# New PSUM column layout for the attention score tiles of the differential and grouped-query units, with the matching score matmuls, maxima and exponentials

A Trainium2 kernel in raw Bass, reviewed for correctness before it was run.

## The reference

~~~python
import math
import jax, jax.numpy as jnp
from jax import lax
import numpy as np
D_MODEL = 2048
BATCH = 1
SEQ = 128
DEPTH = 1
DEC_BATCH = 1
DEC_SEQ = 512
PAST_LEN = 128
GRID_W = 64
HEAD_DIM = 128
N_DIFF_HEADS = 8
DIFF_QK_DIM = HEAD_DIM // 2
N_GQA_HEADS = 8
N_GQA_KV_HEADS = 2
GQA_GROUP = N_GQA_HEADS // N_GQA_KV_HEADS
MIX_WIDTH = (N_DIFF_HEADS + N_GQA_HEADS) * HEAD_DIM
DIFF_QK_W = N_DIFF_HEADS * 2 * DIFF_QK_DIM
DIFF_V_W = N_DIFF_HEADS * HEAD_DIM
GQA_Q_W = N_GQA_HEADS * HEAD_DIM
GQA_KV_W = N_GQA_KV_HEADS * HEAD_DIM
IN_PROJ_W = 2 * DIFF_QK_W + DIFF_V_W + GQA_Q_W + 2 * GQA_KV_W
N_EXPERTS = 16
CAPACITY_FACTOR = 2
D_EXPERT = D_MODEL // 2
Q_BLOCK = 128
ROPE_THETA = 10000.0
NORM_EPS = 1e-6
N_MOD = 6
kernel_name = "hybrid_diff_gqa_ec_diffusion_step"
def lambda_init(layer_idx):
    return 0.8 - 0.6 * math.exp(-0.3 * layer_idx)
def rmsnorm(x, g):
    xf = x.astype(jnp.float32)
    y = xf * lax.rsqrt(jnp.mean(xf * xf, axis=-1, keepdims=True) + NORM_EPS)
    return (y * g.astype(jnp.float32)).astype(x.dtype)
def axial_rope_tables(n, dim, dtype):
    t = jnp.arange(n, dtype=jnp.int32)
    row = (t // GRID_W).astype(jnp.float32)
    col = (t % GRID_W).astype(jnp.float32)
    sec = dim // 2
    inv = ROPE_THETA ** (-jnp.arange(0, sec, 2, dtype=jnp.float32) / sec)
    ang = jnp.stack([row[:, None] * inv, col[:, None] * inv], axis=1)
    ang = jnp.concatenate([ang, ang], axis=-1).reshape(n, dim)
    return jnp.cos(ang).astype(dtype), jnp.sin(ang).astype(dtype)
def apply_rope(x, cos, sin):
    shp = x.shape
    dim = shp[-1]
    xs = x.reshape(shp[:-1] + (2, 2, dim // 4))
    rot = jnp.concatenate([-xs[..., 1:, :], xs[..., :1, :]], axis=-2).reshape(shp)
    bshape = (1, shp[1]) + (1,) * (x.ndim - 3) + (dim,)
    return x * cos.reshape(bshape) + rot * sin.reshape(bshape)
def _to_blocks(q):
    b, n = q.shape[:2]
    q = q.reshape((b, n // Q_BLOCK, Q_BLOCK) + q.shape[2:])
    return jnp.moveaxis(q, 1, 0)
def _from_blocks(o):
    o = jnp.moveaxis(o, 0, 1)
    return o.reshape((o.shape[0], -1) + o.shape[3:])
def diff_attention(q1, q2, k1, k2, v, lam):
    scale = DIFF_QK_DIM ** -0.5
    def block(qs):
        qb1, qb2 = qs
        a1 = jax.nn.softmax(jnp.einsum('bqhd,bkhd->bhqk', qb1, k1).astype(jnp.float32) * scale, axis=-1)
        a2 = jax.nn.softmax(jnp.einsum('bqhd,bkhd->bhqk', qb2, k2).astype(jnp.float32) * scale, axis=-1)
        a = (a1 - lam * a2).astype(v.dtype)
        return jnp.einsum('bhqk,bkhd->bqhd', a, v)
    return _from_blocks(lax.map(block, (_to_blocks(q1), _to_blocks(q2))))
def gqa_attention(q, k, v):
    b, n = q.shape[:2]
    scale = HEAD_DIM ** -0.5
    q = q.reshape(b, n, N_GQA_KV_HEADS, GQA_GROUP, HEAD_DIM)
    def block(qb):
        s = jnp.einsum('bqgrd,bkgd->bgrqk', qb, k).astype(jnp.float32) * scale
        p = jax.nn.softmax(s, axis=-1).astype(v.dtype)
        o = jnp.einsum('bgrqk,bkgd->bqgrd', p, v)
        return o.reshape(o.shape[0], o.shape[1], N_GQA_HEADS, HEAD_DIM)
    return _from_blocks(lax.map(block, _to_blocks(q)))
def ec_moe(h, w_router, w_gate, w_up, w_down):
    b, n, d = h.shape
    cap = CAPACITY_FACTOR * n // N_EXPERTS
    logits = jnp.einsum('bnd,de->bne', h, w_router).astype(jnp.float32)
    aff = jax.nn.softmax(logits, axis=-1)
    gate, idx = lax.top_k(jnp.swapaxes(aff, 1, 2), cap)
    xs = jax.vmap(lambda hb, ib: hb[ib])(h, idx)
    hid = jax.nn.silu(jnp.einsum('becd,edf->becf', xs, w_gate)) * jnp.einsum('becd,edf->becf', xs, w_up)
    out = jnp.einsum('becf,efd->becd', hid, w_down) * gate[..., None].astype(h.dtype)
    return jax.vmap(lambda ob, ib: jnp.zeros((n, d), h.dtype).at[ib.reshape(-1)].add(ob.reshape(-1, d)))(out, idx)
def trunk_layer(x, mod, rope, ctx_kv, lam_init, norm1_g, norm2_g, w_in, w_out, lq1, lk1, lq2, lk2,
                subln_g, qn_g, kn_g, w_router, w_gate, w_up, w_down):
    b, n, _ = x.shape
    sh1, sc1, g1, sh2, sc2, g2 = jnp.split(mod[:, None, :].astype(x.dtype), N_MOD, axis=-1)
    h = rmsnorm(x, norm1_g) * (1 + sc1) + sh1
    p = jnp.einsum('bnd,de->bne', h, w_in)
    splits = [DIFF_QK_W, 2 * DIFF_QK_W, 2 * DIFF_QK_W + DIFF_V_W, 2 * DIFF_QK_W + DIFF_V_W + GQA_Q_W,
              2 * DIFF_QK_W + DIFF_V_W + GQA_Q_W + GQA_KV_W]
    dq, dk, dv, gq, gk, gv = jnp.split(p, splits, axis=-1)
    dq = dq.reshape(b, n, N_DIFF_HEADS, 2, DIFF_QK_DIM)
    dk = dk.reshape(b, n, N_DIFF_HEADS, 2, DIFF_QK_DIM)
    dv = dv.reshape(b, n, N_DIFF_HEADS, HEAD_DIM)
    gq = rmsnorm(gq.reshape(b, n, N_GQA_HEADS, HEAD_DIM), qn_g)
    gk = rmsnorm(gk.reshape(b, n, N_GQA_KV_HEADS, HEAD_DIM), kn_g)
    gv = gv.reshape(b, n, N_GQA_KV_HEADS, HEAD_DIM)
    own_kv = (dk, dv, gk, gv)
    if rope is None:
        dk_all, dv_all, gk_all, gv_all = dk, dv, gk, gv
    else:
        dcos, dsin, gcos, gsin = rope
        dq = apply_rope(dq, dcos, dsin)
        gq = apply_rope(gq, gcos, gsin)
        ck_d, cv_d, ck_g, cv_g = ctx_kv
        dk_all = jnp.concatenate([ck_d.astype(x.dtype), apply_rope(dk, dcos, dsin)], axis=1)
        dv_all = jnp.concatenate([cv_d.astype(x.dtype), dv], axis=1)
        gk_all = jnp.concatenate([ck_g.astype(x.dtype), apply_rope(gk, gcos, gsin)], axis=1)
        gv_all = jnp.concatenate([cv_g.astype(x.dtype), gv], axis=1)
    lam = (jnp.exp(jnp.sum(lq1.astype(jnp.float32) * lk1.astype(jnp.float32)))
           - jnp.exp(jnp.sum(lq2.astype(jnp.float32) * lk2.astype(jnp.float32))) + lam_init)
    o_d = diff_attention(dq[..., 0, :], dq[..., 1, :], dk_all[..., 0, :], dk_all[..., 1, :], dv_all, lam)
    o_d = rmsnorm(o_d, subln_g) * (1.0 - lam_init)
    o_g = gqa_attention(gq, gk_all, gv_all)
    o = jnp.concatenate([o_d.reshape(b, n, DIFF_V_W), o_g.reshape(b, n, GQA_Q_W)], axis=-1)
    x = x + g1 * jnp.einsum('bne,ed->bnd', o, w_out)
    h2 = rmsnorm(x, norm2_g) * (1 + sc2) + sh2
    x = x + g2 * ec_moe(h2, w_router, w_gate, w_up, w_down)
    return x, own_kv
def setup_inputs(seed: int = 0) -> dict:
    key = jax.random.key(seed)
    ks = jax.random.split(key, 32)
    f32 = jnp.float32
    nrm = lambda k, shape, s: jax.random.normal(k, shape, f32) * s
    return {
        "x_prompt": nrm(ks[0], (BATCH, SEQ, D_MODEL), 1.0),
        "x_sample": nrm(ks[1], (DEC_BATCH, DEC_SEQ, D_MODEL), 1.0),
        "c": nrm(ks[2], (DEC_BATCH, D_MODEL), 1.0),
        "cache_diff_k": nrm(ks[3], (DEC_BATCH, DEPTH, PAST_LEN, N_DIFF_HEADS, 2, DIFF_QK_DIM), 1.0),
        "cache_diff_v": nrm(ks[4], (DEC_BATCH, DEPTH, PAST_LEN, N_DIFF_HEADS, HEAD_DIM), 1.0),
        "cache_gqa_k": nrm(ks[5], (DEC_BATCH, DEPTH, PAST_LEN, N_GQA_KV_HEADS, HEAD_DIM), 1.0),
        "cache_gqa_v": nrm(ks[6], (DEC_BATCH, DEPTH, PAST_LEN, N_GQA_KV_HEADS, HEAD_DIM), 1.0),
        "c_ctx": nrm(ks[7], (D_MODEL,), 1.0),
        "norm1_g": 1.0 + nrm(ks[8], (DEPTH, D_MODEL), 0.02),
        "norm2_g": 1.0 + nrm(ks[9], (DEPTH, D_MODEL), 0.02),
        "w_mod": nrm(ks[10], (DEPTH, D_MODEL, N_MOD * D_MODEL), 0.5 * D_MODEL ** -0.5),
        "b_mod": nrm(ks[11], (DEPTH, N_MOD * D_MODEL), 0.02),
        "w_in": nrm(ks[12], (DEPTH, D_MODEL, IN_PROJ_W), D_MODEL ** -0.5),
        "w_out": nrm(ks[13], (DEPTH, MIX_WIDTH, D_MODEL), MIX_WIDTH ** -0.5),
        "diff_lambda_q1": nrm(ks[14], (DEPTH, DIFF_QK_DIM), 0.1),
        "diff_lambda_k1": nrm(ks[15], (DEPTH, DIFF_QK_DIM), 0.1),
        "diff_lambda_q2": nrm(ks[16], (DEPTH, DIFF_QK_DIM), 0.1),
        "diff_lambda_k2": nrm(ks[17], (DEPTH, DIFF_QK_DIM), 0.1),
        "diff_subln_g": 1.0 + nrm(ks[18], (DEPTH, HEAD_DIM), 0.02),
        "gqa_q_norm_g": 1.0 + nrm(ks[19], (DEPTH, HEAD_DIM), 0.02),
        "gqa_k_norm_g": 1.0 + nrm(ks[20], (DEPTH, HEAD_DIM), 0.02),
        "w_router": nrm(ks[21], (DEPTH, D_MODEL, N_EXPERTS), D_MODEL ** -0.5),
        "w_expert_gate": nrm(ks[22], (DEPTH, N_EXPERTS, D_MODEL, D_EXPERT), D_MODEL ** -0.5),
        "w_expert_up": nrm(ks[23], (DEPTH, N_EXPERTS, D_MODEL, D_EXPERT), D_MODEL ** -0.5),
        "w_expert_down": nrm(ks[24], (DEPTH, N_EXPERTS, D_EXPERT, D_MODEL), D_EXPERT ** -0.5),
        "final_norm_g": 1.0 + nrm(ks[25], (D_MODEL,), 0.02),
    }
def reference(x_prompt, x_sample, c, cache_diff_k, cache_diff_v, cache_gqa_k, cache_gqa_v, c_ctx,
              norm1_g, norm2_g, w_mod, b_mod, w_in, w_out, diff_lambda_q1, diff_lambda_k1,
              diff_lambda_q2, diff_lambda_k2, diff_subln_g, gqa_q_norm_g, gqa_k_norm_g, w_router,
              w_expert_gate, w_expert_up, w_expert_down, final_norm_g):
    n_lat = x_sample.shape[1]
    dcos, dsin = axial_rope_tables(n_lat, DIFF_QK_DIM, x_sample.dtype)
    gcos, gsin = axial_rope_tables(n_lat, HEAD_DIM, x_sample.dtype)
    rope = (dcos, dsin, gcos, gsin)
    c_ctx_b = jnp.broadcast_to(c_ctx[None, :], (x_prompt.shape[0], D_MODEL))
    xp, xs = x_prompt, x_sample
    new_dk, new_dv, new_gk, new_gv = [], [], [], []
    for l in range(DEPTH):
        lam_init = lambda_init(l)
        lw = (norm1_g[l], norm2_g[l], w_in[l], w_out[l], diff_lambda_q1[l], diff_lambda_k1[l],
              diff_lambda_q2[l], diff_lambda_k2[l], diff_subln_g[l], gqa_q_norm_g[l], gqa_k_norm_g[l],
              w_router[l], w_expert_gate[l], w_expert_up[l], w_expert_down[l])
        mod_ctx = jnp.einsum('bd,de->be', jax.nn.silu(c_ctx_b), w_mod[l]) + b_mod[l]
        mod_lat = jnp.einsum('bd,de->be', jax.nn.silu(c), w_mod[l]) + b_mod[l]
        xp, (dk, dv, gk, gv) = trunk_layer(xp, mod_ctx, None, None, lam_init, *lw)
        new_dk.append(dk)
        new_dv.append(dv)
        new_gk.append(gk)
        new_gv.append(gv)
        ctx_kv = (cache_diff_k[:, l], cache_diff_v[:, l], cache_gqa_k[:, l], cache_gqa_v[:, l])
        xs, _ = trunk_layer(xs, mod_lat, rope, ctx_kv, lam_init, *lw)
    y_prompt = rmsnorm(xp, final_norm_g)
    y_sample = rmsnorm(xs, final_norm_g)
    return (y_prompt, y_sample, jnp.stack(new_dk, axis=1), jnp.stack(new_dv, axis=1),
            jnp.stack(new_gk, axis=1), jnp.stack(new_gv, axis=1))
_drawn_inputs = setup_inputs
def setup_inputs(seed=0):
    import zlib
    import numpy as np
    out = dict(_drawn_inputs(seed))
    spreads = {}
    factors = {'cache_gqa_k': 8.0,
     'cache_gqa_v': 7.903,
     'norm1_g': 2.94,
     'norm2_g': 8.0,
     'diff_lambda_q1': 8.0,
     'diff_lambda_k1': 4.031,
     'diff_lambda_q2': 3.84,
     'diff_subln_g': 8.0,
     'gqa_q_norm_g': 8.0,
     'gqa_k_norm_g': 2.973,
     'final_norm_g': 7.308,
     'cache_diff_k': 8.0,
     'cache_diff_v': 8.0}
    for name, (base, spread) in spreads.items():
        noise = np.random.default_rng([zlib.crc32(name.encode()), seed]).standard_normal(out[name].shape)
        drawn = base * np.exp(spread * noise) if base else spread * noise
        out[name] = __import__('jax').numpy.asarray(drawn.astype(out[name].dtype))
    for name, factor in factors.items():
        out[name] = (out[name] * factor).astype(out[name].dtype)
    return out
~~~

## The kernel before

This version passed the check below.

Parts that the change does not touch are left out, as marked.

~~~python
import math
from contextlib import ExitStack
import numpy as np
import concourse.bass as bass
from concourse import mybir
from concourse.alu_op_type import AluOpType as ALU
F32 = mybir.dt.float32
F32R = mybir.dt.float32r
BF16 = mybir.dt.bfloat16
U32 = mybir.dt.uint32
ACT = mybir.ActivationFunctionType
AX = mybir.AxisListType.X
P = 128
D = 2048
KC = D // P
LAT, CTX = 512, 128
TOK = LAT + CTX
NT = TOK // P
TL = LAT // P
PAST = 128
NB = 512
HD = 128
DH, GH, KVH = 8, 8, 2
HEADS = DH + GH
GRP = GH // KVH
PROJ = 4608
VW = DH * HD + KVH * HD
NE = 16
DE = 1024
CL, CX = 2 * LAT // NE, 2 * CTX // NE
CAP = CL + CX
EPS = 1e-6
LAM_INIT = 0.8 - 0.6 * math.exp(-0.3 * 0)
GRID_W = 64
DQ = HD // 2
SLOT = 2048
HALF = 1024
RING_A, RING_B, RING_M, RING_O = 4, 2, 2, 4
PLACES = 8
HI_B = 3
HI_D = 3
RING_E = 12
XCH = 24
CXP = 32
ROW_PAD = 16
ORDER = [8, 2, 3, 4, 0, 1, 6, 7, 5]
ROWS_BLOCKS = [b for b in ORDER if b not in (4, 5)]
NORM_BLOCKS = [b for b in ORDER if b >= 6]
KEY_BLOCKS = (8, 2, 3)
HALVES = 8 * len(ORDER)
GROUPS = ["A0", "A1", "A2", "A3", 2, 3, 4]
N_MODA = 2 * KC
N_MAC = 2 * KC
N_PAIRED = N_MODA + N_MAC
MACS_AT = [(14,), (0, 4, 6, 8, 10, 12, 14), tuple(range(0, 16, 2)), tuple(range(2, 16, 2)), tuple(range(0, 16, 2)), (0,)]     + [()] * 3
PAIRS_AT = [()] * 5 + [(6, 9, 12, 15), (2, 6, 10, 14), (), ()]
assert sum(map(len, MACS_AT)) == N_MAC and 2 * sum(map(len, PAIRS_AT)) == 3 * KC - N_MAC
LATE_AT = {1: 3, 2: 3, 3: 3, 4: 3, 5: 3, 6: 1, 7: 2, 8: 2, 9: 3, 10: 3, 11: 3, 12: 3,
           13: 3, 14: 3, 15: 2, 16: 2, 17: 3, 18: 3, 19: 3, 20: 3, 21: 3, 22: 3, 23: 2, 24: 2}
LATE_SUM_AT = {7: 0, 13: 1, 19: 2, 25: 3}
assert sum(LATE_AT.values()) == 4 * KC
def make_units():
    diff = [(t, j) for t in range(TL) for j in range(DH)]
    gqa = [(t, DH + j) for t in range(TL) for j in range(DH)]
    diff.insert(10, (TL, 0))
    diff.insert(20, (TL, 4))
    gqa.insert(15, (TL, DH))
    gqa.insert(25, (TL, DH + 4))
    return [x for pair in zip(diff, gqa) for x in pair]
SEQ = make_units()
UNITS = len(SEQ)
AT = {(t, j + i): u for u, (t, j) in enumerate(SEQ) for i in range(4 if t == TL else 1)}
assert len(AT) == NT * HEADS and all((j < DH) == (u % 2 == 0) for (_, j), u in AT.items())
TURNED = [2, 0, 3, 1]
HI_AT = [10, 11, *range(10), *range(12, 16)]
SAME_BEFORE = [sum((j < DH) == (SEQ[u][1] < DH) for _, j in SEQ[:u]) for u in range(UNITS)]
TAILS = [sum(t < TL and j < DH for t, j in SEQ[:u + 1]) for u in range(UNITS)]
NORMED = sorted(((t, r) for t in range(NT) for r in range(2)), key=lambda x: AT[x[0], 4 * x[1] + 3])
def last_of(t, r):
    return AT[t, 4 * r + 3]
def make_turns():
    want = []
    for t in range(NT):
        want += [(last_of(t, r) + (5 if r < 2 else 3), t, r) for r in range(4)]
    at, after = {}, []
    for u, t, r in sorted(want):
        while u in at:
            u += 1
        if u < UNITS:
            at[u] = (t, r)
        else:
            after.append((t, r))
    return at, after
OT_AT, OT_AFTER = make_turns()
OT_LIST = [OT_AT[u] for u in sorted(OT_AT)] + OT_AFTER
# ... lines 96 to 100 left out
def make_steps():
# ... lines 102 to 123 left out
    n, later, c = N_PAIRED, [], N_MODA
    for o, b in enumerate(ORDER):
        for k in range(12 if o == 0 else 0, KC):
            steps.append(("projk", b, k))
# ... lines 128 to 149 left out
            if o > 0 and ORDER[o - 1] in ROWS_BLOCKS and k >= 6 and k % 2 == 0:
                steps.append(("rows", ORDER[o - 1], (k - 6) // 2))
            if k % 2 == 1:
                u = 8 * o + k // 2
# ... lines 154 to 167 left out
STEPS = make_steps()
# ... lines 169 to 174 left out
LOADS = make_loads()
XP = [s for s in STEPS if s[0] in ("cvec", "vectors", "bmod", "paired", "cache", "x", "rows", "cols")]
# ... lines 177 to 182 left out
XP_TOTAL = len(XP)
ROPED = [(b, t) for b in ROWS_BLOCKS for t in range(NT) if b >= 6 or t < TL]
def proj_count(b, t):
    return ORDER.index(b) * NT + t + 1
def build(nc, a, rope, outs):
# ... lines 188 to 191 left out
    with ctx:
        def sb(name, shape, dt=F32):
            return ctx.enter_context(nc.sbuf_tensor(name, shape, dt))
        def sem(name):
            return ctx.enter_context(nc.semaphore(name))
        acc_d = nc.dram_tensor("acc_d", [TOK, D], F32, kind="Internal").ap()
        x1_d = nc.dram_tensor("x1_d", [TOK, D], F32, kind="Internal").ap()
        rstd_d = nc.dram_tensor("rstd_d", [TOK, ROW_PAD], F32, kind="Internal").ap()
        gv_d = nc.dram_tensor("gv_d", [TOK, KVH * HD], F32, kind="Internal").ap()
        dv_d = nc.dram_tensor("dv_d", [TOK, NB], F32, kind="Internal").ap()
        mod_d = nc.dram_tensor("mod_d", [2, 2, D], F32, kind="Internal").ap()
# ... lines 203 to 209 left out
        END = B0 + 6016
        M0 = Q0 + DH * TOK
        def rounded_views(stage, runs):
            views, at_word = {}, 0
            with ExitStack() as laid:
                for name, offset, count, words in sorted(runs, key=lambda r: r[1]):
                    if offset > at_word:
                        laid.enter_context(nc.sbuf_tensor(f"{stage}_below_{name}", [P, offset - at_word], F32R))
                    views[name] = [laid.enter_context(nc.sbuf_tensor(f"{stage}_{name}{i}", [P, words], F32R))
# ... lines 219 to 221 left out
        OUT_AT = [R0, R0 + SLOT, K0 + HI_D * HALF, K0 + HI_D * HALF + SLOT]
        E_LAST = W0 + 7040
        E_AT = [E_LAST, R0, L0, R0 + SLOT, L0 + SLOT, K0 + HI_D * HALF, L0 + 2 * SLOT, K0 + HI_D * HALF + SLOT,
# ... lines 225 to 252 left out
        assert 2 * D <= DH * TOK
        qT = at(Q0, HEADS, TOK)
        kT = at(K0, DH + KVH, TOK + PAST)
        V = at(H0, NT + 1, VW)
        assert (NT + 1) * VW == 12 * TOK
# ... lines 258 to 265 left out
        E = at(W0, 2, 2, TOK)
        PT = at(W0 + 2560, 2, TOK)
# ... lines 268 to 275 left out
        LATE_BUF = [E_LAST, E_LAST + NB, K0 + HI_D * HALF + 2 * SLOT]
# ... lines 277 to 297 left out
        AHEAD = range(1, 6)
# ... lines 299 to 323 left out
        rg = sb("rg", [P, NT, 4])
        mx = sb("mx", [P, 2])
        nmax = sb("nmax", [P, 4, 2])
        ssum = sb("ssum", [P, 4, 2])
# ... lines 328 to 350 left out
        ps = ctx.enter_context(nc.psum_tensor("ps", [P, 8 * 512], F32))
        def bank(i, n=1):
            return ps[:, 512 * i:512 * (i + n)]
        c_in = sem("c_in")
        mod_landed = [sem(f"mod_landed{i}") for i in range(PLACES + RING_M)]
# ... lines 356 to 396 left out
        lam_exp = sem("lam_exp")
        c_ready = sem("c_ready")
        xp_done = sem("xp_done")
        xp_taken = [sem(f"xp_taken{i}") for i in range(2)]
        A1_ready = sem("A1_ready")
        bias_in = sem("bias_in")
        mod_stored = sem("mod_stored")
        k_used = sem("k_used")
        val_out = sem("val_out")
        proj_done = sem("proj_done")
        proj_taken = sem("proj_taken")
        rowms_ready = sem("rowms_ready")
        rowr_ready = sem("rowr_ready")
        roped = sem("roped")
        k_out = sem("k_out")
        v_out = sem("v_out")
        g1_in = sem("g1_in")
        scored = sem("scored")
        tail_scored = sem("tail_scored")
        max_done = sem("max_done")
        exp_done = sem("exp_done")
        probs_ready = sem("probs_ready")
        pt_done = sem("pt_done")
        pt_copied = sem("pt_copied")
        av_done = sem("av_done")
        diff_taken = sem("diff_taken")
        gqa_taken = sem("gqa_taken")
        oms_ready = sem("oms_ready")
        or_ready = sem("or_ready")
        onorm_ready = sem("onorm_ready")
        ot_done = sem("ot_done")
        ot_taken = sem("ot_taken")
        out_done = sem("out_done")
        out_taken = sem("out_taken")
        x1_done = sem("x1_done")
        x1_squared = sem("x1_squared")
        rt_done = sem("rt_done")
# ... lines 434 to 476 left out
        N_SMALL = 6
        N_STORED = 16 * NT
# ... lines 479 to 537 left out
        def x_dram(t):
            return x_sample[0, P * t:P * (t + 1), :] if t < TL else x_prompt[0]
        def unit(u):
            t, j = SEQ[u]
            nc_, keys = (2 if j < DH else 1), (LAT + PAST if t < TL else 4 * CTX)
            kh = j if j < DH else DH + (j - DH) // GRP
            scale = (DQ if j < DH else HD) ** -0.5
            return t, j, nc_, keys, kh, scale
        def is_diff(u):
            return SEQ[u][1] < DH
        def is_four(u):
            return SEQ[u][0] == TL
        def four_heads(u):
            return range(SEQ[u][1], SEQ[u][1] + 4)
        def key_head(j):
            return j if j < DH else DH + (j - DH) // GRP
        def four_scores(u):
            n = 8 if is_diff(u) else 4
            return S_ps(u)[:, 0:CTX * n].rearrange("p (h k) -> p h k", k=CTX)
        def four_probs(u):
            n = 8 if is_diff(u) else 4
            return E[:, u % 2].rearrange("p c k -> p (c k)")[:, 0:CTX * n].rearrange("p (h k) -> p h k", k=CTX)
        def four_stats(u):
            if is_diff(u):
                v = cstB.rearrange("p v e -> p (v e)")
                return v[:, 0:8], v[:, 8:16], v[:, 16:24], v[:, 24:28]
            v = ss2.rearrange("p t n -> p (t n)")
            return v[:, 0:4], v[:, 4:8], v[:, 8:12], None
        def orow_of(t):
            return orows[t % 2] if t < TL else orows[2]
        def after_take(eng, u):
            eng.wait_ge(diff_taken if is_diff(u) else gqa_taken, SAME_BEFORE[u] + 1)
        def after_turn(eng, t, j):
            if 2 <= t < TL:
                eng.wait_ge(ot_done, OT_LIST.index((t - 2, j // 4)) + 1)
        def S_ps(u):
            return bank(0, 3) if is_diff(u) else bank(3, 2)
        O_ps, four_ps, fifth_ps = bank(7)[:, 0:HD], bank(5), bank(6)
        O_four = bank(7).rearrange("p (h d) -> p h d", h=4)
        block = ctx.enter_context(nc.Block())
        @block.sync
        def _(sp):
            sp.dma_start(vrows[0:16, :], cvec.rearrange("o (k p) -> (o k) p", p=P)).then_inc(c_in, 16)
            sp.dma_start(vrows[16:32, :], c_ctx.rearrange("(k p) -> k p", p=P)).then_inc(c_in, 16)
            for t in range(NT):
                sp.dma_start(xrows[:, t, :], x_dram(t)).then_inc(x_in[t], 16)
            def mod_chunk(n):
                where, s, _ = mod_slot(n)
                if 8 <= n < 13:
                    sp.wait_ge(mod_landed[s], 32)
                    sp.wait_ge(xp_done, transposes_before(("x", n - 8, 3)) + 1)
                elif n in (13, 14, 15):
                    sp.wait_ge(mod_landed[s], 32)
                    after_mod(sp, n - 9)
                elif n >= 16:
# ... lines 593 to 623 left out
            for cols, src in ((slice(DH * HD, VW), gv_d), (slice(0, NB), dv_d)):
                sp.dma_start(V[:, 0:TL, cols], src[0:LAT, :].rearrange("(t p) c -> p t c", p=P)).then_inc(v_in, 16)
                sp.dma_start(V[:, NT, cols], src[LAT:TOK, :]).then_inc(v_in, 16)
            sp.dma_start(V[:, TL, 0:DH * HD], cache_dv.rearrange("b o t h d -> (b o t) (h d)")).then_inc(v_in, 16)
            sp.dma_start(V[:, TL, DH * HD:VW], cache_gv.rearrange("b o t h d -> (b o t) (h d)")).then_inc(v_in, 16)
            out_chunk(0)
            after_products(sp, last, KC - 1)
            out_chunk(1)
            sp.wait_ge(scored, UNITS)
            out_chunk(2)
            out_chunk(3)
# ... lines 635 to 676 left out
        def _(pe):
# ... lines 678 to 682 left out
            for step in STEPS:
# ... lines 684 to 752 left out
                elif kind == "projk":
# ... lines 754 to 770 left out
                    if k < KC - 1:
                        mm.then_inc(k_used, 1)
                elif kind == "rows":
                    _, blk, t = step
                    b = xp_bank(transposes_before(step))
                    if (blk, t) in ROPED:
                        pe.wait_ge(roped, ROPED.index((blk, t)) + 1)
                    else:
                        pe.wait_ge(proj_taken, proj_count(blk, t))
                    for h in range(2 if blk == 8 else 4):
                        mm = pe.transpose(b[:, HD * h:HD * (h + 1)], prow[:, t, HD * h:HD * (h + 1)], ident[:, :])
                    mm.then_inc(xp_done, 1)
            def four_scored(u):
                _, _, comps, _, _, _ = unit(u)
                qs, ks = slice(P * TL, P * NT), slice(LAT + PAST, LAT + PAST + CTX)
                for i, j in enumerate(four_heads(u)):
                    for c in range(comps):
                        rows = slice(0, HD) if comps == 1 else slice(DQ * c, DQ * (c + 1))
                        mm = pe.matmul(four_scores(u)[:, 4 * c + i, :], qT[rows, j, qs], kT[rows, key_head(j), ks],
                                       start=True, stop=True, skip_group_check=True)
                mm.then_inc(scored, 1)
            def scores(u):
                t, j, comps, keys, kh, _ = unit(u)
                S = S_ps(u)
                if u >= 2:
                    pe.wait_ge(exp_done, u - 1)
                if is_four(u):
                    four_scored(u)
                    return
                k0 = 0
                qs = slice(P * t, P * (t + 1))
                if comps == 1:
                    parts = [(0, 0, LAT), (0, LAT, keys)]
                else:
                    parts = [(0, LAT, keys), (1, 384, keys), (0, 0, LAT), (1, 0, 384)]
                for n, (c, lo, hi) in enumerate(parts):
                    if n == 3:
                        pe.wait_ge(tail_scored, TAILS[u])
                    rows = slice(0, HD) if comps == 1 else slice(DQ * c, DQ * (c + 1))
                    mm = pe.matmul(S[:, TOK * c + lo:TOK * c + hi], qT[rows, j, qs], kT[rows, kh, k0 + lo:k0 + hi],
                                   start=True, stop=True, skip_group_check=True)
                    if n == 0 and len(parts) == 4:
                        mm.then_inc(tail_scored, 1)
                mm.then_inc(scored, 1)
            def prob_transposes(u):
                t, j, comps, keys, _, _ = unit(u)
                pe.wait_ge(probs_ready, u + 1)
                if not is_diff(u):
                    pe.wait_ge(exp_done, u + 1)
                if u >= 1:
                    pe.wait_ge(pt_copied, u)
                for b in range(min(4, keys // P)):
                    mm = pe.transpose(four_ps[:, P * b:P * (b + 1)], E[:, u % 2, 0, P * b:P * (b + 1)], ident[:, :])
                if keys > 4 * P:
                    turned = len([v for v in OT_AT if v <= u])
                    if turned:
                        pe.wait_ge(ot_taken, turned)
                    mm = pe.transpose(fifth_ps[:, 0:P], E[:, u % 2, 0, 4 * P:5 * P], ident[:, :])
                mm.then_inc(pt_done, 1)
            def values(u):
                t, j, comps, keys, kh, _ = unit(u)
                if u == 0:
                    pe.wait_ge(v_in, 96)
# ... lines 834 to 836 left out
                if is_four(u):
                    for i, j in enumerate(four_heads(u)):
                        col = HD * key_head(j)
                        mm = pe.matmul(O_four[:, i, :], PT[:, u % 2, P * i:P * (i + 1)], V[:, NT, col:col + HD],
                                       start=True, stop=True, skip_group_check=True)
                else:
                    col = HD * kh
                    nb = keys // P
                    for b in range(nb):
                        mm = pe.matmul(O_ps, PT[:, u % 2, P * b:P * (b + 1)], V[:, b, col:col + HD],
# ... lines 847 to 862 left out
            scores(1)
            for u in range(UNITS):
                if u + 2 < UNITS:
                    scores(u + 2)
                if u in OT_AT:
# ... lines 868 to 871 left out
                prob_transposes(u)
            values(UNITS - 1)
            def late_turn(i):
                if i == 0:
                    pe.wait_ge(pt_copied, UNITS)
                    pe.wait_ge(ot_taken, len(OT_AT))
                if i >= 2:
                    pe.wait_ge(ot_taken, len(OT_AT) + i - 1)
                out_transposes(*OT_AFTER[i], bank(5 + i % 2))
            pe.wait_ge(exp_done, UNITS)
            def raw_transposes(n, t):
                i = NT * n + t
                pe.wait_ge(x1_done, i + 1)
                if i >= 2:
                    pe.wait_ge(rt_taken, i - 1)
                rows = by_pairs(x1[:, t, NB * n:NB * (n + 1)])
                for c in range(4):
                    mm = pe.transpose(bank(5 + i % 2)[:, P * c:P * (c + 1)], rows[:, c // 2, c % 2, :], ident[:, :])
                mm.then_inc(rt_done, 1)
            def router(n, t):
# ... lines 892 to 981 left out
            def landed(e, j):
                pe.wait_ge(xlanded[j % RING_E], e * (16 * (XCH // RING_E)) + 16 * (j // RING_E + 1))
            def latent_round(b, rows, w_pair, start, stop):
                for q in range(4):
                    mm = pe.matmul(bank(b)[32 * q:32 * q + 32, :], rows[:, 32 * (q % 2):32 * (q % 2) + 32], w_pair[q // 2],
                                   start=start, stop=stop, skip_group_check=True)
                return mm
            def context_round(b, rows, w_four, start, stop):
                for q in range(4):
                    mm = pe.matmul(bank(b)[32 * q:32 * q + 32, :], rows, w_four[q], start=start, stop=stop,
# ... lines 992 to 1065 left out
        def _(act):
            was_taken(act, 0)
            act.activation(ctmp[:, :], vecT[:, 0:32], ACT.Exp, scale=-1.0).then_inc(silu_exp, 1)
            def take(i):
                act.wait_ge(xp_done, i + 1)
                return bank(6 + i % 2)
            def block_out(b):
                o = ORDER.index(b)
                former = [x for x in ORDER[:o] if x in ROWS_BLOCKS]
                keys = len([x for x in ORDER[:o] if x in KEY_BLOCKS])
                stored = len([x for x in ORDER[:o] if x in (8, 4)])
                for t in range(NT):
# ... lines 1078 to 1081 left out
                    if former:
                        act.wait_ge(xp_done, transposes_before(("rows", former[-1], t)) + 1)
                        if t == TL and keys:
                            act.wait_ge(k_out, 16 * keys)
                        if stored:
                            act.wait_ge(val_out, 16 * (NT * stored))
# ... lines 1088 to 1094 left out
            for step in STEPS:
                kind = step[0]
                if kind == "lam":
                    act.wait_ge(lam_sum, 1)
                    act.activation(lame[:, :], lams[:, :], ACT.Exp).then_inc(lam_exp, 1)
                elif kind == "xn":
                    t = step[1]
# ... lines 1102 to 1126 left out
                elif kind == "xsplit":
# ... lines 1128 to 1130 left out
                    for dst in (parts_B["x_hi"][k], xT[:, k, :]):
                        for v, cols in ((0, slice(0, LAT)), (1, slice(LAT, TOK))):
                            ins = act.activation(dst[:, cols], xT[:, k, cols], ACT.Identity, bias=modT[:, 0, v, k:k + 1],
                                                 scale=A1[:, v, k:k + 1])
                    ins.then_inc(x_hi_ready, 1)
                elif kind == "block_out":
                    block_out(step[1])
                elif kind == "rows":
                    _, blk, t = step
                    i = transposes_before(step)
                    b = take(i)
                    if blk in (0, 1):
                        dst = qT[:, 4 * blk:4 * blk + 4, P * t:P * (t + 1)]
                    elif blk in (6, 7):
                        dst = qT[:, DH + 4 * (blk - 6):DH + 4 * (blk - 5), P * t:P * (t + 1)]
                    else:
                        col = P * t if t < TL else LAT + PAST
                        dst = kT[:, 4 * (blk - 2):4 * (blk - 1), col:col + P] if blk < 4 else kT[:, DH:DH + KVH, col:col + P]
                    h = dst.shape[1]
                    act.activation(dst, b[:, 0:h * HD].rearrange("p (h t) -> p h t", h=h), ACT.Copy)\
                        .then_inc(xp_taken[i % 2], 1)
                elif kind == "cache":
                    i = transposes_before(step)
                    h0, n = ((0, 4), (4, 4), (8, 2))[step[1]]
                    b = take(i)
                    act.activation(kT[:, h0:h0 + n, LAT:LAT + PAST], b[:, 0:n * HD].rearrange("p (h t) -> p h t", h=n),
                                   ACT.Copy).then_inc(xp_taken[i % 2], 1)
            def exps(u):
                t, j, comps, keys, _, scale = unit(u)
                act.wait_ge(max_done, u + 1)
                if u >= 2:
                    act.wait_ge(pt_done, u - 1)
                if is_four(u):
                    act.activation(four_probs(u), four_probs(u), ACT.Exp, scale=scale).then_inc(exp_done, 1)
                    return
                for c in range(comps):
                    ins = act.activation(E[:, u % 2, c, 0:keys], S_ps(u)[:, TOK * c:TOK * c + keys], ACT.Exp,
                                         bias=nmax[:, u % 4, c:c + 1], scale=scale,
                                         accum_out=ssum[:, u % 4, c:c + 1])
                ins.then_inc(exp_done, 1)
            def take_ot(i, b):
                t, r = OT_LIST[i]
                act.wait_ge(ot_done, i + 1)
                at_ = TURNED.index(r)
                dst = oT[:, 4 * at_:4 * at_ + 4, P * t:P * (t + 1)]
                src = b.rearrange("p (h t) -> p h t", h=4)
                if r < 2:
                    act.activation(dst, src, ACT.Copy, scale=sublnT[:, 0:1]).then_inc(ot_taken, 1)
                else:
                    act.activation(dst, src, ACT.Copy).then_inc(ot_taken, 1)
            def take_diff(u):
                t, j = SEQ[u]
                after_turn(act, t, j)
                act.wait_ge(av_done, u + 1)
                if is_four(u):
# ... lines 1186 to 1200 left out
            exps(0)
            for u in range(UNITS):
                if u + 1 < UNITS:
                    exps(u + 1)
                if u in OT_AT:
                    take_ot(OT_LIST.index(OT_AT[u]), bank(6))
                if u >= 1 and is_diff(u - 1):
                    take_diff(u - 1)
                keys = unit(u)[3]
                act.wait_ge(pt_done, u + 1)
                if u >= 2:
                    act.wait_ge(av_done, u - 1)
                ins = act.activation(PT[:, u % 2, 0:min(keys, LAT)], four_ps[:, 0:min(keys, LAT)], ACT.Copy)
                if keys > LAT:
                    ins = act.activation(PT[:, u % 2, LAT:keys], fifth_ps[:, 0:keys - LAT], ACT.Copy)
                ins.then_inc(pt_copied, 1)
                if u == UNITS - 2:
                    act.wait_ge(scored, UNITS)
                    high_out(0)
                if u == UNITS - 1:
                    act.wait_ge(v_out, 32)
                    high_head(0)
                    high_head(1)
                    high_out(1)
            act.wait_ge(av_done, UNITS)
            high_head(2)
            high_head(3)
# ... lines 1228 to 1269 left out
            act.wait_ge(route_ready, 1)
            act.activation(aff[:, :, :], logit[:, :, :], ACT.Exp).then_inc(lexp_done, 1)
            act.wait_ge(g2_stored, 16)
            act.dma_start(G2[0:CL, :], mod_d[1, 0].partition_broadcast(CL)).then_inc(g2_in, 16)
            act.dma_start(G2[CL:CAP, :], mod_d[1, 1].partition_broadcast(CX)).then_inc(g2_in, 16)
            def scale_gathered(n, cols):
                if n > 0:
                    act.wait_ge(t1_done, n + 2)
                if n in AHEAD:
                    act.wait_ge(rows_ahead, 32 * len(AHEAD))
                    rows, factor = ahead[n - 1], rstdP[0:CAP, n - 1, 0:1]
                else:
                    act.wait_ge(gathered, 32 * (n + 1 - (len(AHEAD) if n > 0 else 0)))
                    rows, factor = xs, xs[0:CAP, D:D + 1]
                act.activation(xsP[0:CAP, cols].rearrange("c (i r p) -> c i r p", r=2, p=P), by_pairs(rows[0:CAP, cols]), ACT.Copy,
                               scale=factor).then_inc(xs_scaled, 1)
            for g in range(3):
# ... lines 1287 to 1327 left out
        def _(pool):
# ... lines 1329 to 1403 left out
            def late_load(j):
# ... lines 1405 to 1408 left out
                pool.dma_start(at(LATE_BUF[j % 3], NB), w_mod_v[k, :, 5 * D + NB * q:5 * D + NB * (q + 1)])\
                    .then_inc(late_landed[j % 3], 16)
            pool.wait_ge(scored, UNITS)
            late = 0
            for n in range(3):
# ... lines 1414 to 1473 left out
        def _(dve):
# ... lines 1475 to 1488 left out
            def mean_squares(b):
                W, h = (KVH * HD, KVH) if b == 8 else (NB, NB // HD)
                for t in range(NT):
# ... lines 1492 to 1495 left out
                    link(dve.tensor_tensor(rz[:, 0:W], v, v, ALU.mult))
                    ins = dve.tensor_reduce(ssg[:, t, 0:h], rz[:, 0:W].rearrange("p (h d) -> p h d", h=h), AX, ALU.add)
                    link(ins)
                dve.tensor_scalar(ssg[:, :, 0:h], ssg[:, :, 0:h], 1.0 / HD, EPS, ALU.mult, ALU.add).then_inc(rowms_ready, 1)
            def shape_rows(b, t):
# ... lines 1501 to 1504 left out
                W = KVH * HD if b == 8 else NB
# ... lines 1506 to 1560 left out
            for step in STEPS:
# ... lines 1562 to 1609 left out
                elif kind == "lam":
                    link(dve.tensor_tensor(lamv[:, 0], lamv[:, 0], lamv[:, 1], ALU.mult))
                    dve.tensor_reduce(lams[:, :], lamv[:, 0], AX, ALU.add).then_inc(lam_sum, 1)
                    dve.wait_ge(lam_exp, 1)
                    link(dve.tensor_tensor(neglam[:, :], lame[:, 1:2], lame[:, 0:1], ALU.subtract))
# ... lines 1615 to 1649 left out
                    dve.tensor_tensor(w_lo, raw, w_hi.bitcast(F32), ALU.subtract).then_inc(w_lo_ready, 1)
                elif kind == "xsplit":
                    k = step[1]
                    dve.wait_ge(x_hi_ready, k + 1)
                    dve.tensor_tensor(parts_B["x_lo"][k][:, :], xT[:, k, :], parts_B["x_hi"][k][:, :].bitcast(F32),
                                      ALU.subtract).then_inc(x_lo_ready, 1)
                elif kind == "squares":
                    mean_squares(step[1])
                elif kind == "shape":
                    shape_rows(step[1], step[2])
            def maxima(u):
                t, j, comps, keys, _, scale = unit(u)
                dve.wait_ge(scored, u + 1)
                if u >= 1:
                    dve.wait_ge(max_done, u)
                if is_four(u):
                    link(dve.tensor_reduce(four_stats(u)[0], four_scores(u), AX, ALU.max))
                    return
                link(dve.tensor_reduce(mx[:, 0:comps],
                                       S_ps(u)[:, 0:comps * TOK].rearrange("p (c k) -> p c k", c=comps)[:, :, 0:keys],
                                       AX, ALU.max))
                dve.tensor_scalar(nmax[:, u % 4, 0:comps], mx[:, 0:comps], -scale, None, ALU.mult).then_inc(max_done, 1)
            def four_shifted(u):
                dve.wait_ge(pt_done, u - 1)
                dve.tensor_tensor(four_probs(u), four_scores(u), bc(four_stats(u)[0], CTX, 2), ALU.subtract)\
                    .then_inc(max_done, 1)
            def four_combine(u):
                probs = four_probs(u)
                _, total, inverse, factor = four_stats(u)
                dve.wait_ge(exp_done, u + 1)
                dve.wait_ge(probs_ready, u)
                link(dve.tensor_reduce(total, probs, AX, ALU.add))
                if not is_diff(u):
                    dve.reciprocal(inverse, total).then_inc(probs_ready, 1)
                    return
                link(dve.reciprocal(inverse, total))
                link(dve.scalar_tensor_tensor(out=factor, in0=total[:, 0:4], scalar=neglam[:, 0:1], in1=inverse[:, 4:8],
                                              op0=ALU.mult, op1=ALU.mult))
                link(dve.tensor_tensor(probs[:, 4:8, :], probs[:, 4:8, :], bc(factor, CTX, 2), ALU.mult))
                dve.tensor_tensor(probs[:, 0:4, :], probs[:, 0:4, :], probs[:, 4:8, :], ALU.add).then_inc(probs_ready, 1)
            def combine(u):
                t, j, comps, keys, _, _ = unit(u)
                if is_four(u):
                    four_combine(u)
                    return
                dve.wait_ge(exp_done, u + 1)
                if comps == 1:
                    dve.reciprocal(rsum[:, u % 4, 0:1], ssum[:, u % 4, 0:1]).then_inc(probs_ready, 1)
                    return
# ... lines 1699 to 1701 left out
                link(dve.scalar_tensor_tensor(out=coef[:, :], in0=ssum[:, u % 4, 0:1], scalar=neglam[:, 0:1],
                                              in1=rsum[:, u % 4, 1:2], op0=ALU.mult, op1=ALU.mult))
                dve.scalar_tensor_tensor(out=E[:, u % 2, 0, 0:keys], in0=E[:, u % 2, 1, 0:keys], scalar=coef[:, 0:1],
                                         in1=E[:, u % 2, 0, 0:keys], op0=ALU.mult, op1=ALU.add).then_inc(probs_ready, 1)
            dve.wait_ge(k_out, 48)
            def take_gqa(u):
                t, j = SEQ[u]
                after_turn(dve, t, j)
                dve.wait_ge(av_done, u + 1)
# ... lines 1711 to 1715 left out
            def head_squares(t, r):
# ... lines 1717 to 1720 left out
                link(dve.tensor_tensor(o3, od, od, ALU.mult))
                link(dve.tensor_reduce(sso[:, v, hs], o3, AX, ALU.add))
                dve.tensor_scalar(sso[:, v, hs], sso[:, v, hs], 1.0 / HD, EPS, ALU.mult, ALU.add).then_inc(oms_ready, 1)
            def head_norms(t, r):
# ... lines 1725 to 1737 left out
            combine(0)
            for u in range(UNITS):
                if u + 2 < UNITS:
                    maxima(u + 2)
                if u >= 1 and not is_diff(u - 1):
                    take_gqa(u - 1)
                if u + 1 < UNITS:
                    combine(u + 1)
                if u + 2 < UNITS and is_four(u + 2):
                    four_shifted(u + 2)
                for t, r in NORMED:
# ... lines 1749 to 1754 left out
            low_head(1)
            take_gqa(UNITS - 1)
            head_squares(TL - 1, 1)
            low_out(1)
# ... lines 1759 to 1823 left out
            dve.wait_ge(x1_squared, 4 * NT)
            link(dve.tensor_reduce(ms2[:, :], ss2[:, :, :], AX, ALU.add))
            dve.tensor_scalar(ms2[:, :], ms2[:, :], 1.0 / D, EPS, ALU.mult, ALU.add).then_inc(ms2_ready, 1)
            dve.wait_ge(rstd2_ready, 1)
# ... lines 1828 to 1833 left out
            link(ins)
            link(dve.tensor_reduce(lmax[:, :], logit[:, :, :], AX, ALU.max))
            dve.tensor_tensor(logit[:, :, :], logit[:, :, :], bc(lmax[:, :], NE, 2), ALU.subtract).then_inc(route_ready, 1)
            dve.wait_ge(lexp_done, 1)
            link(dve.tensor_reduce(lmax[:, :], aff[:, :, :], AX, ALU.add))
            link(dve.reciprocal(lmax[:, :], lmax[:, :]))
            dve.tensor_tensor(aff[:, :, :], aff[:, :, :], bc(lmax[:, :], NE, 2), ALU.mult).then_inc(route_ready, 1)
            dve.wait_ge(route_turned, 1)
            link(dve.tensor_copy(affT[:, 0:LAT], bank(1)[0:NE, :]))
            link(dve.tensor_copy(affT[:, LAT:TOK], bank(2)[0:NE, 0:CTX]))
            for lo, hi, at0, count in ((0, LAT, 0, CL), (LAT, TOK, CL, CX)):
# ... lines 1845 to 1851 left out
            link(dve.tensor_copy(idxf[:, :], idx[:, :]))
            dve.tensor_scalar(idxf[:, CL:CAP], idxf[:, CL:CAP], float(LAT), None, ALU.add).then_inc(route_ready, 1)
            dve.wait_ge(route_turned, 2)
            link(dve.tensor_copy(gateC[:, :], bank(3)[0:CAP, 0:NE]))
# ... lines 1856 to 1967 left out
_INS = ["x_prompt", "x_sample", "c", "cache_diff_k", "cache_diff_v", "cache_gqa_k", "cache_gqa_v", "c_ctx",
# ... lines 1969 to 1971 left out
_OUTS = [(1, CTX, D), (1, LAT, D), (1, 1, CTX, DH, 2, DQ), (1, 1, CTX, DH, HD), (1, 1, CTX, KVH, HD),
         (1, 1, CTX, KVH, HD)]
def kernel(**inputs):
# ... lines 1975 to 1978 left out
    for name in _INS:
        v = np.ascontiguousarray(inputs[name])
        arrays[f"in_{name}"] = v
        args.append(nc.dram_tensor(f"in_{name}", v.shape, F32, kind="ExternalInput").ap())
    arrays["in_rope"] = rope_tables()
    rope = nc.dram_tensor("in_rope", arrays["in_rope"].shape, F32, kind="ExternalInput").ap()
    outs = [nc.dram_tensor(f"out_{i}", s, F32, kind="ExternalOutput").ap() for i, s in enumerate(_OUTS)]
# ... lines 1986 to 1989 left out
~~~

## The change

The change gives the two components of a differential score tile their own pairs of PSUM banks, component 0 at column 0 and component 1 at column 1024. Matmuls from the two 64-row halves of the array then never write the same bank within a unit, so the `tail_scored` semaphore and its wait inside each differential unit can go. The grouped-query tile moves to column 1664, so both kinds of unit still fit in the first five banks. The maxima read both components through one strided view, and the exponentials take their slice from the new `S_ps(u, c, keys)`.

~~~diff
--- before.py
+++ after.py
@@ -73,9 +73,8 @@
 assert len(AT) == NT * HEADS and all((j < DH) == (u % 2 == 0) for (_, j), u in AT.items())
 TURNED = [2, 0, 3, 1]
 HI_AT = [10, 11, *range(10), *range(12, 16)]
 SAME_BEFORE = [sum((j < DH) == (SEQ[u][1] < DH) for _, j in SEQ[:u]) for u in range(UNITS)]
-TAILS = [sum(t < TL and j < DH for t, j in SEQ[:u + 1]) for u in range(UNITS)]
 NORMED = sorted(((t, r) for t in range(NT) for r in range(2)), key=lambda x: AT[x[0], 4 * x[1] + 3])
 def last_of(t, r):
     return AT[t, 4 * r + 3]
 def make_turns():
@@ -411,9 +410,8 @@
         k_out = sem("k_out")
         v_out = sem("v_out")
         g1_in = sem("g1_in")
         scored = sem("scored")
-        tail_scored = sem("tail_scored")
         max_done = sem("max_done")
         exp_done = sem("exp_done")
         probs_ready = sem("probs_ready")
         pt_done = sem("pt_done")
@@ -552,9 +550,9 @@
         def key_head(j):
             return j if j < DH else DH + (j - DH) // GRP
         def four_scores(u):
             n = 8 if is_diff(u) else 4
-            return S_ps(u)[:, 0:CTX * n].rearrange("p (h k) -> p h k", k=CTX)
+            return S_ps(u, 0, CTX * n).rearrange("p (h k) -> p h k", k=CTX)
         def four_probs(u):
             n = 8 if is_diff(u) else 4
             return E[:, u % 2].rearrange("p c k -> p (c k)")[:, 0:CTX * n].rearrange("p (h k) -> p h k", k=CTX)
         def four_stats(u):
@@ -569,10 +567,14 @@
             eng.wait_ge(diff_taken if is_diff(u) else gqa_taken, SAME_BEFORE[u] + 1)
         def after_turn(eng, t, j):
             if 2 <= t < TL:
                 eng.wait_ge(ot_done, OT_LIST.index((t - 2, j // 4)) + 1)
-        def S_ps(u):
-            return bank(0, 3) if is_diff(u) else bank(3, 2)
+        S_GQA = 2 * 1024 - 384
+        def S_ps(u, c, keys):
+            at0 = 1024 * c if is_diff(u) else S_GQA
+            return ps[:, at0:at0 + keys]
+        def S_both(keys):
+            return ps[:, 0:2048].rearrange("p (c k) -> p c k", c=2)[:, :, 0:keys]
         O_ps, four_ps, fifth_ps = bank(7)[:, 0:HD], bank(5), bank(6)
         O_four = bank(7).rearrange("p (h d) -> p h d", h=4)
         block = ctx.enter_context(nc.Block())
         @block.sync
@@ -790,28 +792,23 @@
                                        start=True, stop=True, skip_group_check=True)
                 mm.then_inc(scored, 1)
             def scores(u):
                 t, j, comps, keys, kh, _ = unit(u)
-                S = S_ps(u)
                 if u >= 2:
                     pe.wait_ge(exp_done, u - 1)
                 if is_four(u):
                     four_scored(u)
                     return
                 k0 = 0
                 qs = slice(P * t, P * (t + 1))
                 if comps == 1:
-                    parts = [(0, 0, LAT), (0, LAT, keys)]
+                    parts = [(0, 0, 384), (0, 384, keys)]
                 else:
-                    parts = [(0, LAT, keys), (1, 384, keys), (0, 0, LAT), (1, 0, 384)]
-                for n, (c, lo, hi) in enumerate(parts):
-                    if n == 3:
-                        pe.wait_ge(tail_scored, TAILS[u])
+                    parts = [(0, 0, LAT), (1, 0, LAT), (0, LAT, keys), (1, LAT, keys)]
+                for c, lo, hi in parts:
                     rows = slice(0, HD) if comps == 1 else slice(DQ * c, DQ * (c + 1))
-                    mm = pe.matmul(S[:, TOK * c + lo:TOK * c + hi], qT[rows, j, qs], kT[rows, kh, k0 + lo:k0 + hi],
+                    mm = pe.matmul(S_ps(u, c, keys)[:, lo:hi], qT[rows, j, qs], kT[rows, kh, k0 + lo:k0 + hi],
                                    start=True, stop=True, skip_group_check=True)
-                    if n == 0 and len(parts) == 4:
-                        mm.then_inc(tail_scored, 1)
                 mm.then_inc(scored, 1)
             def prob_transposes(u):
                 t, j, comps, keys, _, _ = unit(u)
                 pe.wait_ge(probs_ready, u + 1)
@@ -1163,9 +1160,9 @@
                 if is_four(u):
                     act.activation(four_probs(u), four_probs(u), ACT.Exp, scale=scale).then_inc(exp_done, 1)
                     return
                 for c in range(comps):
-                    ins = act.activation(E[:, u % 2, c, 0:keys], S_ps(u)[:, TOK * c:TOK * c + keys], ACT.Exp,
+                    ins = act.activation(E[:, u % 2, c, 0:keys], S_ps(u, c, keys), ACT.Exp,
                                          bias=nmax[:, u % 4, c:c + 1], scale=scale,
                                          accum_out=ssum[:, u % 4, c:c + 1])
                 ins.then_inc(exp_done, 1)
             def take_ot(i, b):
@@ -1664,11 +1661,10 @@
                     dve.wait_ge(max_done, u)
                 if is_four(u):
                     link(dve.tensor_reduce(four_stats(u)[0], four_scores(u), AX, ALU.max))
                     return
-                link(dve.tensor_reduce(mx[:, 0:comps],
-                                       S_ps(u)[:, 0:comps * TOK].rearrange("p (c k) -> p c k", c=comps)[:, :, 0:keys],
-                                       AX, ALU.max))
+                S = S_both(keys) if comps == 2 else S_ps(u, 0, keys).rearrange("p (c k) -> p c k", c=1)
+                link(dve.tensor_reduce(mx[:, 0:comps], S, AX, ALU.max))
                 dve.tensor_scalar(nmax[:, u % 4, 0:comps], mx[:, 0:comps], -scale, None, ALU.mult).then_inc(max_done, 1)
             def four_shifted(u):
                 dve.wait_ge(pt_done, u - 1)
                 dve.tensor_tensor(four_probs(u), four_scores(u), bc(four_stats(u)[0], CTX, 2), ALU.subtract)\
~~~

## The check

The check is the build for the chip, then a run in the instruction-level simulator with its race detector on. The run must end, and the outputs must be finite and agree with the reference within bounds. The ways it can end:

A. it passes
B. a data race: two accesses to the same memory (SBUF, PSUM or DRAM) that nothing orders, a PSUM bank conflict among them
C. a semaphore race: a wait that different increments can meet, or an increment or clear that is not ordered with a wait and can change what the wait sees
D. deadlock or hang: instructions wait on each other for ever, whether the build finds the cycle, the simulator stops, or the run times out
E. NaN or inf turns up in an output or on the way
F. wrong values: finite, but they differ from the reference by more than the check allows
G. a read of memory that was never written or still holds another tile's data, or an access out of bounds
H. the build refuses the kernel: no space, an operand or instruction that the hardware rules do not allow, or a check of the builder such as low-precision accumulation
I. the chip stops the program with an error

## The review, before the run

**Layout in numbers.** A bank holds 512 fp32 columns.
- Differential component 0 is at 0..640, in banks 0 and 1.
- Differential component 1 is at 1024..1664, in banks 2 and 3. Its tail takes 1536..1664 of bank 3.
- `S_GQA = 2 * 1024 - 384` is 1664, so a grouped-query tile is 1664..2304: 384 columns of bank 3 and 256 of bank 4.

No bytes overlap. Bank 3 is now shared between even (differential) and odd (grouped-query) units. Before, `bank(0, 3)` and `bank(3, 2)` were disjoint.

**Matmul shapes: safe.** The grouped-query split `[(0, 0, 384), (0, 384, keys)]` breaks at column 2048, so neither matmul crosses a bank. The four differential parts land in banks 0, 2, 1 and 3, one each. The two row halves never meet within a unit, so removing `tail_scored` is justified there.

**Four-head context units: safe by shape.** The differential one takes 0..1024, with component 0 in bank 0 and component 1 in bank 1. The grouped-query one takes 1664..2176 in 128-column pieces, and 2048 is a piece boundary.

**Views: safe.** `S_both` has step 1024, count 2 and 640 columns, all written before `scored` rises. The `ACT.Exp` input is the same range that the matmuls wrote.

**Written bits: safe.** Every score matmul has `start=True, stop=True`. Clearing bank 3's bits leaves the neighbour's data alone, and nothing accumulates there.

**Counts: safe.** `scored`, `max_done` and `exp_done` still rise once per unit. The visible increment and wait on `tail_scored` go together.

**Bank 3 across engines: the place deserving least trust.** The only gate on a score write is `if u >= 2: pe.wait_ge(exp_done, u - 1)`. It covers the exponentials of units 0 to u-2, which was enough when adjacent units had separate banks. It says nothing about unit u-1, which now reads the same bank.

- Start: `scores(1)` follows `scores(0)` with no wait on a reader. `maxima(0)` waits for `scored` 1 and then has VectorE read 0..640 and 1024..1664, the last 128 columns from bank 3. Meanwhile TensorE writes unit 1 into 1664..2048 of bank 3. Nothing orders the two.
- Unit 2: `scores(2)` waits for `exp_done` 1, so only unit 0's exponentials are known to be finished. Its last part writes 1536..1664 in bank 3. ScalarE may be in `exps(1)` reading 1664..2304, since its loop runs `exps(u + 1)` without waiting for that PE work. `maxima(1)` is equally unordered.
- Unit 3: `scores(3)` waits for `exp_done` 2, that is units 0 and 1. It writes bank 3 while `exps(2)` or `maxima(2)` may be reading unit 2's component 1 tail.

The other visible waits do not close this. `prob_transposes` waits on `probs_ready` and `pt_copied` of older units, and PE issues `scores(u + 2)` before `prob_transposes(u)`. ScalarE reading unit u+1 while PE writes unit u+2 is the intended overlap of the pipeline.

All 128 partitions take part, so no quadrant separation helps. The Trainium skill's page "PSUM — Partial Sum Buffer" says a TensorE write and a VectorE or ScalarE access to one bank and quadrant collide even at disjoint columns, and that guarding must go by bank. The old `tail_scored` wait guarded exactly such a same-bank, different-column case, so bank granularity already mattered in this kernel.

A repair would put the grouped-query tile back at column 2048, in banks 4 and 5, and find another home for `four_ps`. Otherwise `scores(u)` would have to wait for `exp_done` u, which gives up the overlap.

**Remaining doubts.** A detector that compares only bytes would let this pass. An unseen use of the old `S_ps(u)` signature would fail the build, but every visible use was converted. Numerics are unchanged.

Chances: A 0.14, B 0.79, C 0.01, D 0.01, E 0.005, F 0.02, G 0.01, H 0.01, I 0.005.

Forecast: B

## The result

The version failed with a data race.

~~~text
PsumBankConflict: PSUM bank conflict (core 0): DVE READ(ps) and the earlier PE WRITE(ps) both use PSUM bank 3, partitions 0-31, and nothing orders them: the earlier instruction is PE instruction #2622 and engine DVE is only synchronized with PE instructions through #2621. Two engines may not access one 2048-byte PSUM bank within the same 32-partition quadrant at the same time, reads included and whether or not their bytes overlap (here partitions 0-127 on PE and 0-127 on DVE): the bank is one single-ported RAM per partition and the hardware does not arbitrate. On trn2 the NEFF runs to completion and NRT reports TRAINIUM_NC_ERROR_TYPE_PSUM_COLLISION (NRT_EXEC_COMPLETED_WITH_ERR, code 1004), a colliding read can return corrupted data and a colliding Activation or DVE write is mostly dropped; measured for every pairing of a PE write, an Activation read or write and a DVE read or write in one block, clean across quadrants and across banks. Order the two with a semaphore wait, or put them on different banks. (neuron-cc's scheduler fences such pairs, in a pass concourse does not run; Tile serializes the accesses to each PSUM bank.)
Prior Instruction I-3463 :  PE Matmult out=[dt.float32@ps_set+1664:[[4096, 128], [1, 384]]] in=[dt.float32@arena_set+36864:[[51584, 128], [1, 384]], dt.float32@arena_set+25600:[[51584, 128], [1, 128]]] start_tensor_calc=True stop_tensor_calc=True tile_size=(128, 128) tile_position=(0, 0) 
Current Instruction I-9882 : DVE TensorReduce wait:S[scored]>=1 out=[dt.float32@mx_set:[[2, 128], [1, 2]]] in=[dt.float32@ps_set:[[4096, 128], [1024, 2], [1, 640]]] op=AluOpType.max axis=AxisListType.X  update:S[dve_step]++1
~~~

## The repair

A later version passed the same check. Against the failing version:

~~~diff
--- before.py
+++ after.py
@@ -68,18 +68,19 @@
     gqa.insert(25, (TL, DH + 4))
     return [x for pair in zip(diff, gqa) for x in pair]
 SEQ = make_units()
 UNITS = len(SEQ)
 AT = {(t, j + i): u for u, (t, j) in enumerate(SEQ) for i in range(4 if t == TL else 1)}
 assert len(AT) == NT * HEADS and all((j < DH) == (u % 2 == 0) for (_, j), u in AT.items())
 TURNED = [2, 0, 3, 1]
 HI_AT = [10, 11, *range(10), *range(12, 16)]
 SAME_BEFORE = [sum((j < DH) == (SEQ[u][1] < DH) for _, j in SEQ[:u]) for u in range(UNITS)]
+TAILS = [sum(t < TL and j < DH for t, j in SEQ[:u + 1]) for u in range(UNITS)]
 NORMED = sorted(((t, r) for t in range(NT) for r in range(2)), key=lambda x: AT[x[0], 4 * x[1] + 3])
 def last_of(t, r):
     return AT[t, 4 * r + 3]
 def make_turns():
     want = []
     for t in range(NT):
         want += [(last_of(t, r) + (5 if r < 2 else 3), t, r) for r in range(4)]
     at, after = {}, []
     for u, t, r in sorted(want):
@@ -405,18 +406,19 @@
         proj_done = sem("proj_done")
         proj_taken = sem("proj_taken")
         rowms_ready = sem("rowms_ready")
         rowr_ready = sem("rowr_ready")
         roped = sem("roped")
         k_out = sem("k_out")
         v_out = sem("v_out")
         g1_in = sem("g1_in")
         scored = sem("scored")
+        tail_scored = sem("tail_scored")
         max_done = sem("max_done")
         exp_done = sem("exp_done")
         probs_ready = sem("probs_ready")
         pt_done = sem("pt_done")
         pt_copied = sem("pt_copied")
         av_done = sem("av_done")
         diff_taken = sem("diff_taken")
         gqa_taken = sem("gqa_taken")
         oms_ready = sem("oms_ready")
@@ -562,24 +564,24 @@
             v = ss2.rearrange("p t n -> p (t n)")
             return v[:, 0:4], v[:, 4:8], v[:, 8:12], None
         def orow_of(t):
             return orows[t % 2] if t < TL else orows[2]
         def after_take(eng, u):
             eng.wait_ge(diff_taken if is_diff(u) else gqa_taken, SAME_BEFORE[u] + 1)
         def after_turn(eng, t, j):
             if 2 <= t < TL:
                 eng.wait_ge(ot_done, OT_LIST.index((t - 2, j // 4)) + 1)
-        S_GQA = 2 * 1024 - 384
+        S_STEP = 2 * NB - P
         def S_ps(u, c, keys):
-            at0 = 1024 * c if is_diff(u) else S_GQA
+            at0 = S_STEP * c if is_diff(u) else 3 * NB
             return ps[:, at0:at0 + keys]
         def S_both(keys):
-            return ps[:, 0:2048].rearrange("p (c k) -> p c k", c=2)[:, :, 0:keys]
+            return ps[:, 0:2 * S_STEP].rearrange("p (c k) -> p c k", c=2)[:, :, 0:keys]
         O_ps, four_ps, fifth_ps = bank(7)[:, 0:HD], bank(5), bank(6)
         O_four = bank(7).rearrange("p (h d) -> p h d", h=4)
         block = ctx.enter_context(nc.Block())
         @block.sync
         def _(sp):
             sp.dma_start(vrows[0:16, :], cvec.rearrange("o (k p) -> (o k) p", p=P)).then_inc(c_in, 16)
             sp.dma_start(vrows[16:32, :], c_ctx.rearrange("(k p) -> k p", p=P)).then_inc(c_in, 16)
             for t in range(NT):
                 sp.dma_start(xrows[:, t, :], x_dram(t)).then_inc(x_in[t], 16)
@@ -795,25 +797,29 @@
                 t, j, comps, keys, kh, _ = unit(u)
                 if u >= 2:
                     pe.wait_ge(exp_done, u - 1)
                 if is_four(u):
                     four_scored(u)
                     return
                 k0 = 0
                 qs = slice(P * t, P * (t + 1))
                 if comps == 1:
-                    parts = [(0, 0, 384), (0, 384, keys)]
+                    parts = [(0, 0, LAT), (0, LAT, keys)]
                 else:
-                    parts = [(0, 0, LAT), (1, 0, LAT), (0, LAT, keys), (1, LAT, keys)]
-                for c, lo, hi in parts:
+                    parts = [(0, LAT, keys), (1, LAT, keys), (0, 0, 384), (1, P, LAT), (0, 384, LAT), (1, 0, P)]
+                for n, (c, lo, hi) in enumerate(parts):
+                    if n == 5:
+                        pe.wait_ge(tail_scored, TAILS[u])
                     rows = slice(0, HD) if comps == 1 else slice(DQ * c, DQ * (c + 1))
                     mm = pe.matmul(S_ps(u, c, keys)[:, lo:hi], qT[rows, j, qs], kT[rows, kh, k0 + lo:k0 + hi],
                                    start=True, stop=True, skip_group_check=True)
+                    if n == 0 and comps == 2:
+                        mm.then_inc(tail_scored, 1)
                 mm.then_inc(scored, 1)
             def prob_transposes(u):
                 t, j, comps, keys, _, _ = unit(u)
                 pe.wait_ge(probs_ready, u + 1)
                 if not is_diff(u):
                     pe.wait_ge(exp_done, u + 1)
                 if u >= 1:
                     pe.wait_ge(pt_copied, u)
                 for b in range(min(4, keys // P)):
~~~

## Which parts matter

Each of these was run through the same check:

- only the part of the repair at lines 77 to 77 (from `NORMED = sorted(((t, r) for t in range(NT) for r in range(2)), key=lam`) of the failing version: failed with a data race, as before
- only the part of the repair at lines 414 to 414 (from `max_done = sem("max_done")`) of the failing version: failed with a data race, as before
- the repair without its part at lines 811 to 811 (from `mm.then_inc(scored, 1)`) of the failing version: deadlocked ("DeadlockException: Deadlock detected! / simulate(): machine quiescent with 60 timeline(s) still parked — deadlock: /   core 0 I-237: parked on SemWait { wait: SyncWait { sync_type: semaphore, id: 193, ant_name: Some("scored"), wait_mode: sem_ge_imm, wait_value: Some(68), wait_reg: None }, receive_overhead_ns: 0 }")

## Why

**The fault.** The new layout makes two adjacent units share PSUM bank 3 (columns 1536 to 2047). The lines are `S_GQA = 2 * 1024 - 384` and `at0 = 1024 * c if is_diff(u) else S_GQA`.

- A differential unit's component 1 occupies 1024..1664, so its last 128 columns are in bank 3.
- A grouped-query tile starts at 1664, so its first 384 columns are in bank 3.

The bytes do not overlap, but the bank is common. Before the change the two kinds used `bank(0, 3)` and `bank(3, 2)`, which share no bank.

**Order of events.** Unit 0 is differential and unit 1 is grouped-query. `scores` waits only under `if u >= 2:`, so nothing holds unit 1's matmuls back from unit 0's readers.

The reduce in the message waits for `S[scored]>=1`. `dve.wait_ge(scored, u + 1)` gives 1 only for u = 0, so it is `maxima(0)`. Its input `[1024, 2], [1, 640]` reads 0..640 and 1024..1664.

That wait synchronizes VectorE with PE through #2621. The next instruction, #2622, writes 384 columns from 1664. That is the part `(0, 0, 384)`, the first matmul of `scores(1)`. Both use bank 3 and nothing orders them.

By the visible lines the same gap recurs later. `pe.wait_ge(exp_done, u - 1)` covers units up to u-2, while unit u-1 may still be being read. The printed message names one conflict.

**What removes it.** `S_STEP = 2 * NB - P` is 896, and grouped-query tiles go to `3 * NB` = 1536.

- Component 0 is at 0..640 and component 1 at 896..1536, so differential units use banks 0 to 2.
- Grouped-query units use 1536..2176, banks 3 and 4.
- The four-head units use 0..1024 and 1536..2048.

Adjacent units share no bank. Units two apart are covered by the existing `exp_done` wait. This is a cure, because the accesses now go to different banks.

`S_both` and the new `parts` follow from the layout. With the failing version's parts, `(1, 0, LAT)` would write 896..1408 and `(0, 384, keys)` would write 1920..2176, each crossing a bank boundary.

**What has nothing to do with this race.** `TAILS` alone and the `tail_scored` definition alone each failed with the data race as before. They belong to a second matter that the repaired layout brings back. Component 0's tail (512..640) and component 1's head (896..1024) share bank 1 and are written from different row halves. The wait at `n == 5` orders those two writes.

The run without the increment shows that wait and increment belong together. In code order PE issues part 0, which no longer increments `tail_scored`. It then reaches `pe.wait_ge(tail_scored, TAILS[u])` before part 5, and only after that `mm.then_inc(scored, 1)`. For unit 0, `TAILS[0]` is 1 and no instruction raises the semaphore. PE stops there, and waiters on `scored` stay parked. The printed timeline waits for 68, which is `UNITS`; several engines have such a wait, and the print does not name the engine.

**Not settled.** The layout lines without any `tail_scored` lines: not run. The later unordered pairs, such as `scores(2)` against `exps(1)`, were not reported by a run.

## On a chip

Yes, whenever the two accesses overlap in time: the Trainium skill's page "PSUM — Partial Sum Buffer" measures a TensorE write against a VectorE or ScalarE access in one bank and quadrant, disjoint columns included, as a collision that ends with status 1004 and mostly gives the reader wrong data. The tool message gives the same status and says that a colliding read can return corrupted data. No run on a chip is shown for this kernel.

## The review in hindsight

The review was right, and its first case is the pair that the tool reported: "`scores(1)` follows `scores(0)` with no wait on a reader", with `maxima(0)` reading 1024..1664 while unit 1 is written into 1664..2048. The deciding step was to turn the layout into bank numbers, note that bank 3 was "now shared between even (differential) and odd (grouped-query) units", and then ask which units the wait on `exp_done` covers.

There is a small flaw in the suggested repair. It would put the grouped-query tile "back at column 2048, in banks 4 and 5", but the earlier version had it at `bank(3, 2)`, which is column 1536. Returning there requires shrinking the differential tile to three banks. The review did not consider that; the actual repair does it with a step of 896, so `four_ps` keeps its bank. That layout brings back the bank shared by the two row halves, and with it `tail_scored`.

## What to carry to other kernels

When a change moves PSUM tiles, write out the bank range of each tile for every kind of unit, and treat two tiles in one bank as one resource even when their columns are disjoint. Then check that the existing waits cover every pair of units that now shares a bank: a wait reaching back two units does not by itself order neighbours, which matters once they share a bank. A semaphore that looks redundant after a layout change may be needed again when the layout is altered, and its wait and increment must return together, since the wait alone hung here.
